# A change to a kernel

A Trainium2 kernel in raw Bass. Each change is traced through the code before it is run; then its result is given, and at the end why.

## The inputs

From the reference program:

~~~python
D_MODEL = 1024
BATCH = 1
SEQ = 256
DEPTH = 2
GRID_W = 64
CTX_LEN = 256
ATT_HEADS = 8
ATT_KV_HEADS = 2
ATT_HEAD_DIM = 64
ATT_GROUP = ATT_HEADS // ATT_KV_HEADS
WINDOW = 128
ATT_BLOCK = 128
ATT_SPAN = ATT_BLOCK + 2 * WINDOW
ROPE_THETA = 10000.0
ML_HEADS = 4
ML_QK_DIM = 64
ML_V_DIM = 128
ML_CHUNK = 64
ML_CONV = 5
GATE_CAP = 15.0
ATT_WIDTH = ATT_HEADS * ATT_HEAD_DIM
ATT_KV_WIDTH = ATT_KV_HEADS * ATT_HEAD_DIM
ML_QK_WIDTH = ML_HEADS * ML_QK_DIM
ML_WIDTH = ML_HEADS * ML_V_DIM
ML_GATES = 4 * ML_HEADS
MIX_WIDTH = ATT_WIDTH + ML_WIDTH
SPLIT_SIZES = (ATT_WIDTH, ATT_KV_WIDTH, ATT_KV_WIDTH, ML_QK_WIDTH, ML_QK_WIDTH, ML_WIDTH, ML_WIDTH, ML_GATES)
IN_WIDTH = ATT_WIDTH + 2 * ATT_KV_WIDTH + 2 * ML_QK_WIDTH + 2 * ML_WIDTH + ML_GATES
FFN_DIM = 2816
N_EXPERTS = 8
TOP_K = 2
EPS = 1e-6
HEAD_DIM = 64
N_MIX_HEADS = D_MODEL // HEAD_DIM
CONV_WIDTH = D_MODEL // 4
CONV_GROUPS = CONV_WIDTH // HEAD_DIM
RET_HEADS = (N_MIX_HEADS - CONV_GROUPS) // 2
def setup_inputs(seed=0):
    out = dict(first_inputs(seed))
    for name, value in second_inputs(seed + 1).items():
        if name != "x":
            out[name + "_2"] = value
    return out
def setup_inputs(seed=0):
    import zlib
    import numpy as np
    out = dict(_drawn_inputs(seed))
    spreads = {}
    factors = {'norm1_g': 3.488,
     'norm2_g': 3.143,
     'conv_b': 7.092,
     'attn_sink': 8.0,
     'g_att': 5.706,
     'g_ml': 7.583,
     'b_router': 8.0,
     'rel_bias_2': 5.198}
    for name, (base, spread) in spreads.items():
        noise = np.random.default_rng([zlib.crc32(name.encode()), seed]).standard_normal(out[name].shape)
        drawn = base * np.exp(spread * noise) if base else spread * noise
        out[name] = jnp.asarray(drawn.astype(out[name].dtype))
    for name, factor in factors.items():
        out[name] = (out[name] * factor).astype(out[name].dtype)
    return out
~~~

## The kernel

This version passes the check below. Parts that the changes do not touch are left out, as marked.

~~~python
import math
import numpy as np
import concourse.bass as bass
# ... lines 4 to 14 stand in the diff
NEG = -1.0e30
EPS = 1e-6
LN_EPS = 1e-5
ALPHA = (2.0 * 2) ** 0.25
def param_layout():
# ... lines 20 to 26 left out
    at, out = 0, {}
# ... lines 28 to 36 left out
    at, out = 0, {}
# ... lines 38 to 67 left out
    col = (t % 64).astype(np.float32)
# ... lines 69 to 121 left out
class Op:
    def __init__(self, fn, after, sem=None, val=0):
        self.fn, self.sem, self.val = fn, sem, val
        self.after = []
        self.marked = False
        self.case = None
        self.dma = sem is not None
# ... lines 129 to 136 left out
class Queue:
    def __init__(self, sem):
        self.sem, self.ops, self.pending = sem, [], []
    def do(self, fn, *after, case=None):
        op = Op(fn, after)
        op.case = case
        op.queue = id(self)
        op.wait(*self.pending)
        self.pending = []
        self.ops.append(op)
        return op
    def dma(self, fn, sem, val, *after):
        op = Op(fn, after, sem, val)
        op.wait(*self.pending)
        self.pending = []
# ... lines 152 to 159 left out
    def emit(self, e, wide_test=None):
        seen = {}
        at = 0
        while at < len(self.ops):
            case = self.ops[at].case
            end = at
            while end < len(self.ops) and self.ops[end].case == case:
                end += 1
            run = self.ops[at:end]
            at = end
            if case is None:
                self.emit_run(e, run, seen)
                continue
            other = dict(seen)
            with e.If(wide_test(e, case)):
                self.emit_run(e, run, other, True)
            with e.Else():
                self.emit_run(e, run, seen, False)
    def emit_run(self, e, run, seen, *form):
        for op in run:
            need = {}
            for a in op.after:
                k = id(a.sem)
# ... lines 183 to 194 left out
    last = {}
    for op in ops:
        last[op.queue] = op
# ... lines 198 to 200 left out
        self.n, self.used, self.load, self.last = n, 0, None, []
class Seg:
    def __init__(self, slot, off, w):
        self.slot, self.off, self.w = slot, off, w
# ... lines 205 to 208 left out
def build(nc, np_cols, nc_cols, finish_plan):
    ctx = ExitStack()
    plan = []
    stream = []
    with ctx:
        def sb(name, cols, dt=F32):
            return ctx.enter_context(nc.sbuf_tensor(name, [128, cols], dt))
        def sem(name):
            return ctx.enter_context(nc.semaphore(name))
        PE, DV, AC, GP, SP = (Queue(sem(f"s_{x}")) for x in ("pe", "dve", "act", "pool", "sp"))
        s_ring = [sem(f"s_ring{i}") for i in range(RING)]
# ... lines 220 to 231 left out
        CS = sb("consts", nc_cols)
        CB = sb("constb", 384, BF16)
        XT = sb("XT", 8 * 512)
        HT = sb("HT", 8 * 512)
        BIAS = sb("BIAS", 6 * 256)
# ... lines 237 to 246 stand in the diff
        def par(name, i=0, w=1, rows=128):
            o = players[name][0] + i
            return PR[0:rows, o:o + w]
        def con(name, i=0, w=None, rows=128):
            o, full = clay[name]
            w = full if w is None else w
            return CS[0:rows, o + i:o + i + w]
        def view(t, off, *dims):
            n = 1
            for d in dims:
                n *= d
            a = t[:, off:off + n]
            if len(dims) == 1:
                return a
            names = "abcd"[:len(dims)]
            return a.rearrange(f"p ({' '.join(names)}) -> p {' '.join(names)}",
# ... lines 263 to 269 stand in the diff
                dst = ring[:, (n % RING) * SLOT:(n % RING + 1) * SLOT]
                s.load = Op(lambda e, n=n, dst=dst: e.dma_start(dst, W["w"][n]), (),
                            s_ring[n % RING], 16 * (n // RING + 1))
# ... lines 273 to 279 stand in the diff
            w = g.w if w is None else w
            o = (g.slot.n % RING) * SLOT + g.off + c
            return ring[:, o:o + w]
        W = {}
        counts = {}
        free = [(b, []) for b in range(8)]
        def take():
            b, toks = free.pop(0)
            PE.pending += toks
            return b
        def give(b, *toks):
            free.append((b, list(toks)))
        def mm(out, lhsT, rhs, start, stop, *after, segs=()):
            op = PE.do(lambda e: e.matmul(out, lhsT, rhs, start=start, stop=stop,
                                          skip_group_check=True), *after)
            for g in segs:
                op.wait(g.slot.load)
                g.slot.last.append(op)
            return op
        def tr(out, in_, *after):
            return PE.do(lambda e: e.transpose(out, in_, con("I")), *after)
        def act(out, in_, func, *after, bias=0.0, scale=1.0, accum=None):
            if accum is None:
                return AC.do(lambda e: e.activation(out, in_, func, bias=bias, scale=scale), *after)
            return AC.do(lambda e: e.activation(out, in_, func, bias=bias, scale=scale, accum_out=accum),
                         *after)
        def copy(q, out, in_, *after):
            if q is AC:
                return AC.do(lambda e: e.copy(out, in_), *after)
            return q.do(lambda e: e.tensor_copy(out, in_), *after)
        def tt(out, a, b, op, *after, q=None):
            return (q or DV).do(lambda e: e.tensor_tensor(out, a, b, op), *after)
        def ts(out, a, s1, s2, op0, op1, *after, q=None):
            if s2 is None:
                return (q or DV).do(lambda e: e.tensor_scalar(out, a, s1, None, op0), *after)
            return (q or DV).do(lambda e: e.tensor_scalar(out, a, s1, s2, op0, op1), *after)
        def stt(out, a, s, b, op0, op1, *after):
            return DV.do(lambda e: e.scalar_tensor_tensor(out=out, in0=a, scalar=s, in1=b, op0=op0,
                                                          op1=op1), *after)
        def recip(out, a, *after):
            return DV.do(lambda e: e.reciprocal(out, a), *after)
        def barrier():
            last = [q.ops[-1] for q in (PE, DV, AC, GP) if q.ops]
            for q in (PE, DV, AC, GP):
                q.pending += last
        def load(i, dst, src):
            return AC.dma(lambda e: e.dma_start(dst, src), s_load[i], 16)
        loads = [load(0, PR[:, :], p_in), load(1, CS[:, 0:1024], c_in[:, 0:1024]),
                 load(2, XT[:, :], x_in), load(3, CS[:, 1024:], c_in[:, 1024:])]
# ... lines 329 to 402 left out
        SQ = view(arena, 17264, 2, 512)
        RS = view(arena, 18288, 512)
        sq_free = [None, None]
        def each(after, k):
            return after[k] if isinstance(after, list) and len(after) == 8 else after
        def stats(src, nblk, n, mat, eps, after=None, rs=None):
# ... lines 409 to 418 left out
        def adaln(l, name, shift, t0, after, mod_op):
# ... lines 420 to 423 left out
            for k in range(8):
                o = tt(H[:, k, t0:512], X[:, k, t0:512], RS[:, 0:n], ALU.mult, r)
                toks = []
                for c, (u, v) in ((0, (256, 512)), (1, (0, 256))):
                    if u < t0:
                        continue
                    toks.append(act(H[:, k, u:v], H[:, k, u:v], ACT.Identity, o, mod_op,
# ... lines 431 to 436 stand in the diff
            for k in range(nk):
                g = seg(key, idx, 128 * k, c0, M)
                op = mm(banks[b][0:M, 0:n], wap(g), rhs(k), k == 0, k == nk - 1,
                        after[k] if after else None, segs=[g])
            pump(pumping[0])
            return b, op
        def gemm_tok(key, idx, c0, w, lhs, toks, after=None):
# ... lines 444 to 476 left out
        x_ready = None
        for l in range(2):
# ... lines 479 to 488 left out
            KMZ = view(arena, 7680, 4, 512)
            V_M = view(arena, 9728, 4, 512)
            CP = view(arena, 11776, 4, 520)
            GR = view(arena, 13856, 512)
            TMP = view(arena, 14368, 2, 512)
            zero = GP.do(lambda e: e.memset(arena[:, 2048:4096], 0.0))
            zero2 = GP.do(lambda e: e.memset(arena[:, 7680:9728], 0.0))
            zero3 = GP.do(lambda e: e.memset(arena[:, 11776:13856], 0.0))
            xs = slice(256, 512)
            tmp_free = [None, None]
            def rope(dst, src_ready, q_ap, i, R, cos, sin, w=256):
                b = take()
                m = mm(banks[b][:, 0:w], con(R), q_ap, True, True, src_ready)
                a = tt(TMP[:, i % 2, 0:w], banks[b][:, 0:w], con(sin), ALU.mult, m, tmp_free[i % 2])
# ... lines 503 to 574 left out
            for j in range(4):
# ... lines 576 to 588 left out
                lo = 256 * s0
                bias = par(f"cb{l}", j)
                if j < 2:
                    conv_ready.append(act(QM[:, j, lo:512], cv[:, j, lo:512], ACT.Silu, o, bias=bias))
                else:
                    for r in (0, 64):
                        h = 2 * (j - 2) + r // 64
                        conv_ready.append(act(KMZ[r:r + 64, h, :], cv[r:r + 64, j, :], ACT.Silu, o, zero2,
                                              bias=par(f"cb{l}", j, 1)[r:r + 64, :]))
            barrier()
            AT = H
            PB = view(arena, 11776, 3, 512)
# ... lines 601 to 608 stand in the diff
                nk = 512 if c else 256
                b = take()
                q0 = 256 * c + 128 * qb
                j = 2 * (h // 4) + h % 2
                op = mm(banks[b][:, 0:nk], Q[:, h // 2, q0:q0 + 128], KZ[:, j, 0:nk], True, not c)
                if c:
                    lo = 384 if qb == 0 else 256
                    op = mm(banks[b][:, lo:lo + 128], IB, WM0 if qb == 0 else WM1, False, True)
                sc[i] = (b, op)
            def weights(i):
                h, c, qb = tiles[i]
# ... lines 620 to 657 left out
            barrier()
            ROW = view(arena, 0, 2, 512)
            LF = view(arena, 1024, 2, 512)
            BC = view(arena, 2048, 2, 512)
            MX = view(arena, 3072, 2, 512)
            MLN = view(arena, 11776, 2, 4, 512)[:, :, :, :]
            WD = view(arena, 15872, 2, 512)
            SWD = [view(arena, 0, 2048)]
            zr = GP.do(lambda e: e.memset(arena[:, 0:4096], 0.0))
            gates = []
            for gi, dst in ((0, ROW[0:4, 0, :]), (1, LF[0:4, 0, :]), (2, ROW[0:4, 1, :]), (3, LF[0:4, 1, :])):
                b = take()
                m = mm(banks[b][0:4, :], con("sel", 4 * gi, 4, 16), GR[0:16, :], True, True)
                o = copy(AC if gi % 2 else DV, dst, banks[b][0:4, :], m, zr)
# ... lines 672 to 805 left out
            barrier()
# ... lines 807 to 868 left out
            else:
# ... lines 870 to 908 left out
                mm(banks[b][0:1, 16:24], ones[:, 0:1], sel[:, 0, :], True, False)
                m = mm(banks[b][0:1, 16:24], ones[:, 0:1], sel[:, 1, :], False, True)
                pos = rt[:, 9]
                o = tt(pos, banks[b][:, 0:16].rearrange("p (t e) -> p t e", e=8), sel, ALU.mult, m, osel)
# ... lines 913 to 931 stand in the diff
                        b = take()
                        for k in range(4):
                            m = tr(banks[b][:, 128 * k:128 * k + 128],
                                   H[:, 4 * hf + k, 256 + 128 * tb:384 + 128 * tb], ht[4 * hf + k])
# ... lines 936 to 943 stand in the diff
                               opos, free_of["pk"])
                    bs = [take() for _ in range(4)]
                    outs = []
                    for d in range(8):
                        def go(e, wide, d=d):
                            n = 256 if wide else 128
                            dst = banks[bs[d // 2]][:, 256 * (d % 2):256 * (d % 2) + n]
                            for tb in range(2):
                                i = e.matmul(dst, HTOK[:, tb, 128 * d:128 * d + 128], PK[:, tb, 0:n],
                                             start=tb == 0, stop=tb == 1, skip_group_check=True)
# ... lines 954 to 962 stand in the diff
                def spread_ready(e_):
                    for tb in range(2):
                        o = ts(PW[:, tb, :], con("iota"), pos[:, tb, e_:e_ + 1], cw[:, tb, e_:e_ + 1],
                               ALU.is_equal, ALU.mult, opos, ocw, free_of["pw"])
                    b = take()
                    for sbk in range(2):
                        for tb in range(2):
                            dst = banks[b][:, 256 * sbk + 128 * tb:256 * sbk + 128 * tb + 128]
                            src = PW[:, tb, 128 * sbk:128 * sbk + 128]
                            m = PE.do(lambda e, wide, dst=dst, src=src: e.transpose(dst, src, con("I")), o,
                                      case=e_)
# ... lines 974 to 977 left out
                def spread(e_, ys, sc):
                    for q in range(4):
                        b = take()
                        def go(e, wide, q=q, b=b):
                            for d in (2 * q, 2 * q + 1):
                                dst = banks[b][:, 256 * (d % 2):256 * (d % 2) + 256]
                                for sbk in range(2 if wide else 1):
                                    i = e.matmul(dst, YS[:, sbk, 128 * d:128 * d + 128], SC[:, sbk, :],
                                                 start=sbk == 0, stop=sbk == (1 if wide else 0),
                                                 skip_group_check=True)
                            return i
                        m = PE.do(go, ys, sc, case=e_)
                        ya = YA[:, 2 * q:2 * q + 2, :]
                        src = banks[b][:, :].rearrange("p (d n) -> p d n", d=2)
                        if e_ == 0:
                            o = copy(DV, ya, src, m)
                        else:
                            o = tt(ya, ya, src, ALU.add, m)
# ... lines 996 to 1058 stand in the diff
                m = mm(banks[b][:, 0:256], con("M1024"), X[:, k, xs], k == 0, k == 7, after[k])
            mu = SQ[:, 1, 256:512]
            c = copy(DV, mu, banks[b][:, 0:256], m, sq_free[1])
# ... lines 1062 to 1069 left out
            give(b, o)
            o = recip(r, r, o)
            o = act(r, r, ACT.Sqrt, o)
# ... lines 1073 to 1079 stand in the diff
            RK = view(arena, 768, 6, 256)
            RV = view(arena, 2304, 2, 384)
            RG = view(arena, 3072, 3, 256)
# ... lines 1083 to 1087 left out
            ZC = view(arena, 7936, 2, 260)
            TMP = view(arena, 8456, 2, 256)
            RO = view(arena, 8968, 3, 256)
# ... lines 1091 to 1099 stand in the diff
            z3 = GP.do(lambda e: e.memset(arena[:, 7936:8456], 0.0))
            xr = lambda k: X[:, k, xs]
            xl = lambda k, tb: X[:, k, 256 + 128 * tb:384 + 128 * tb]
            key, ix = "w_in_2", (l,)
            tmp_free = [None, None]
            def rotary(dst, q_ap, ready, i):
                b = take()
                m = mm(banks[b][:, 0:256], con("R2"), q_ap, True, True, ready)
# ... lines 1108 to 1111 left out
                for d_, r0, r1 in dst:
                    toks.append(tt(d_, q_ap[r0:r1, :], TMP[r0:r1, i % 2, :], ALU.add, c))
                tmp_free[i % 2] = toks
# ... lines 1115 to 1127 stand in the diff
            qr, kr = [], []
            for m_ in range(3):
                qr.append(rotary([(RQ[:, m_, :], 0, 128)], RQ[:, m_, :], rq[m_], m_))
# ... lines 1131 to 1134 left out
            for part in range(3):
                for tb, b, op in gemm_tok(key, ix, 768 + 128 * part, 128, xl, range(2)):
                    c = copy(AC, RV[:, tb, 128 * part:128 * part + 128], banks[b][:, 0:128], op)
                    give(b, c)
# ... lines 1139 to 1154 stand in the diff
            for part in range(3):
                for tb, b, op in gemm_tok(key, ix, 2304 + 128 * part, 128, xl, range(2)):
# ... lines 1157 to 1173 stand in the diff
            CAT = view(HT, 0, 8, 256)
            for j in range(2):
                y = CAT[:, 6 + j, :]
                o = ts(y, ZC[:, j, 0:256], par(f"cw2{l}", 3 * j), None, ALU.mult, None)
# ... lines 1178 to 1181 left out
            for h in range(6):
                for s in range(2):
                    b = take()
                    lo = 128 * s
# ... lines 1186 to 1270 left out
            barrier()
            res = []
            for m_ in range(8):
                b, op = gemm("w_out_2", (l,), 128 * m_, lambda k: CAT[:, k, :], 256)
                o = stt(X[:, m_, xs], X[:, m_, xs], ALPHA, banks[b][:, 0:256], ALU.mult, ALU.add, op)
# ... lines 1276 to 1294 stand in the diff
                o = ts(y, AP_[:, i, 0:256], par(f"fcw{l}", 3 * m_), None, ALU.mult, None, c, ac_free[i])
                for j in range(1, 3):
# ... lines 1297 to 1313 stand in the diff
        nslots = len(stream)
        W["w"] = nc.dram_tensor("in_w", [nslots, 128, SLOT], F32, kind="ExternalInput").ap()
        for s in stream:
            if s.n >= RING:
                s.load.wait(last_of_each(stream[s.n - RING].last))
# ... lines 1319 to 1339 stand in the diff
            GP.emit(e)
    return plan, nslots
def pack_params(I):
# ... lines 1343 to 1377 left out
    I = {k: np.ascontiguousarray(v) for k, v in inputs.items()}
    nc = _bacc.Bacc("TRN2", target_bir_lowering=False, num_devices=1)
    plan, nslots = build(nc, param_layout()[1], const_layout()[1], None)
    Wd = np.zeros((nslots, 128, SLOT), np.float32)
    I["w_mod.T"] = I["w_mod"].transpose(0, 2, 1)
    for key, idx, r0, c0, w, n, off in plan:
# ... lines 1384 to 1393 left out
~~~

## The check

Each version is built for the chip and then run in the instruction-level simulator with its race detector on. The run must end, and the outputs must be finite and agree with the reference within bounds. A version can fail by a data race, a semaphore race, a deadlock, NaN or inf, wrong values, a read of memory that it has not written, or a refusal by the build. The simulator fills memory that was never written with NaN and refuses most reads of bytes that still belong to an earlier tile.

## Change 1, to the kernel above

~~~diff
--- before.py
+++ after.py
@@ -4,11 +4,14 @@
 from concourse import mybir
 from contextlib import ExitStack
 F32 = mybir.dt.float32
+F32R = mybir.dt.float32r
+UNITS = 3
+UNIT = 1024
 BF16 = mybir.dt.bfloat16
 ALU = mybir.AluOpType
 ACT = mybir.ActivationFunctionType
 AX = mybir.AxisListType
-RING = 6
+RING = 4
 SLOT = 2048
 FF = 2816
 NF = FF // 128
@@ -237,10 +240,11 @@
         MOD = sb("MOD", 192)
         MS = sb("MS", 64)
         small = sb("small", 256)
-        CROW = sb("CROW", 2048)
-        JUNK = sb("JUNK", 2048, BF16)
         CNT = sb("CNT", 8, mybir.dt.int32)
-        arena = sb("arena", 18800)
+        def share(*tensors):
+            with ExitStack() as part:
+                return [part.enter_context(nc.sbuf_tensor(n_, [128, w_], d_)) for n_, w_, d_ in tensors]
+        CROW, JUNK, arena = share(("CROW", 2048, F32), ("JUNK", 2048, BF16), ("arena", 18800, F32))
         banks = [ctx.enter_context(nc.psum_tensor(f"bank{i}", [128, 512], F32)) for i in range(8)]
         players, _ = param_layout()
         clay, _ = const_layout()
@@ -263,7 +267,7 @@
                                **{names[i]: dims[i] for i in range(len(dims))})
         X = view(XT, 0, 8, 512)
         H = view(HT, 0, 8, 512)
-        def seg(key, idx, r0, c0, w):
+        def seg(key, idx, r0, c0, w, parts=None):
             if not stream or stream[-1].used + w > SLOT:
                 s = Slot(len(stream))
                 n = s.n
@@ -273,7 +277,10 @@
                 stream.append(s)
             s = stream[-1]
             g = Seg(s, s.used, w)
-            plan.append((key, idx, r0, c0, w, s.n, s.used))
+            at = s.used
+            for r_, c_, w_ in parts or [(r0, c0, w)]:
+                plan.append((key, idx, r_, c_, w_, s.n, at))
+                at += w_
             s.used += w
             return g
         def wap(g, c=0, w=None):
@@ -431,6 +438,39 @@
                                     bias=md[:, 8 * shift + k, c:c + 1], scale=ms[:, k, c:c + 1]))
                 out.append(toks)
             return out
+        units = {}
+        def new_units(UH, UL):
+            units.update(hi=UH, lo=UL, n=0, free=[None] * UNITS)
+        def split(g, case=None):
+            u = units["n"] % UNITS
+            units["n"] += 1
+            hi = units["hi"][:, UNIT * u:UNIT * u + g.w]
+            lo = units["lo"][:, UNIT * u:UNIT * u + g.w]
+            raw, hi32 = wap(g), hi.bitcast(F32)
+            a = AC.do(lambda e, *f: e.copy(hi, raw), g.slot.load, units["free"][u], case=case)
+            b = DV.do(lambda e, *f: e.tensor_tensor(lo, raw, hi32, ALU.subtract), a, units["free"][u],
+                      case=case)
+            g.slot.last += [a, b]
+            return hi, lo, u, b
+        def split_rest(q, hi, lo, src, *after, case=None, form=None):
+            a = AC.do(lambda e, *f: e.copy(hi, src), *after, case=case)
+            b = DV.do(lambda e, *f: e.tensor_tensor(lo, src, hi.bitcast(F32), ALU.subtract), a, *after,
+                      case=case)
+            return b
+        def gemm_split(key, idx, c0, hi, lo, n, nk=8, after=None, bank=None, col=0):
+            b = take() if bank is None else bank
+            dst = banks[b][:, col:col + n]
+            for k0 in range(0, nk, 8):
+                ks = range(k0, min(k0 + 8, nk))
+                g = seg(key, idx, 0, 0, 128 * len(ks), [(128 * k, c0, 128) for k in ks])
+                wh, wl, u, ready = split(g)
+                for k in ks:
+                    c = slice(128 * (k - k0), 128 * (k - k0) + 128)
+                    mm(dst, wh[:, c], hi(k), k == 0, False, ready, after[k] if after else None)
+                    mm(dst, wh[:, c], lo(k), False, False)
+                    op = mm(dst, wl[:, c], hi(k), False, k == nk - 1)
+                units["free"][u] = op
+            return b, op
         pumping = [0]
         def gemm(key, idx, c0, rhs, n, nk=8, M=128, after=None):
             b = take()
@@ -601,8 +641,8 @@
             PT = view(arena, 14368, 2, 4, 256)
             pb_free = [None] * 3
             pt_free = [None, None]
-            units = ([(h, 0) for h in range(8)] if l == 0 else []) + [(h, 1) for h in range(8)]
-            tiles = [(h, c, qb) for h, c in units for qb in range(2)]
+            pairs = ([(h, 0) for h in range(8)] if l == 0 else []) + [(h, 1) for h in range(8)]
+            tiles = [(h, c, qb) for h, c in pairs for qb in range(2)]
             sc, sm, pt, ob_ = {}, {}, {}, {}
             def scores(i):
                 h, c, qb = tiles[i]
@@ -913,19 +953,23 @@
                 opos = ts(pos, pos, -1.0, None, ALU.add, None, o)
                 ocnt = copy(DV, CNT[0:1, :], banks[b][0:1, 16:24], m)
                 give(b, o, ocnt)
-                def load_counts(e):
-                    for i in range(8):
-                        counts[i] = e.value_load(CNT[0:1, i:i + 1], min_val=0, max_val=256)
-                PE.do(load_counts, ocnt)
-                HTOK = view(arena, 0, 2, 1024)
-                HG = view(arena, 2048, 8, 256)
-                G = view(arena, 4096, NF, 256)
-                YS = view(arena, 9728, 2, 1024)
-                YA = view(arena, 11776, 8, 256)
-                AS = view(arena, 13824, 2, 256)
-                PK = view(arena, 14336, 2, 256)
-                PW = view(arena, 14848, 2, 256)
-                SC = view(arena, 15360, 2, 256)
+                HTOK = None
+                UH, UL, HGh, HGl, Gh, Gl, HTK, ASx, GTx, PKx, PWx, SCx = share(
+                    ("UH1", UNITS * UNIT, F32R), ("UL1", UNITS * UNIT, F32R), ("HGh", 2048, F32R),
+                    ("HGl", 2048, F32R), ("Gh", NF * 256, F32R), ("Gl", NF * 256, F32R), ("HTK", 2048, F32),
+                    ("ASx", 1024, F32), ("GTx", 1024, F32), ("PKx", 512, F32), ("PWx", 512, F32),
+                    ("SCx", 512, F32))
+                barrier()
+                new_units(UH, UL)
+                HTOK = view(HTK, 0, 2, 1024)
+                HGh, HGl = view(HGh, 0, 8, 256), view(HGl, 0, 8, 256)
+                Gh, Gl = view(Gh, 0, NF, 256), view(Gl, 0, NF, 256)
+                AS, GT = view(ASx, 0, 2, 512), view(GTx, 0, 2, 512)
+                PK = view(PKx, 0, 2, 256)
+                PW = view(PWx, 0, 2, 256)
+                SC = view(SCx, 0, 2, 256)
+                YS = view(HT, 0, 2, 1024)
+                YA = view(HT, 2048, 8, 256)
                 htok = []
                 for tb in range(2):
                     for hf in range(2):
@@ -936,8 +980,14 @@
                         c = copy(AC if hf else DV, HTOK[:, tb, 512 * hf:512 * hf + 512], banks[b][:, :], m)
                         give(b, c)
                         htok.append(c)
+                barrier()
                 free_of = {"pk": None, "pw": None, "sc": None, "hg": None, "g": None, "ys": None}
-                as_free = [None, None]
+                def halves(q, fn, *after, case):
+                    def go(e, wide):
+                        if wide:
+                            fn(e, 1)
+                        return fn(e, 0)
+                    return q.do(go, *after, case=case)
                 def pick(e_):
                     for tb in range(2):
                         o = ts(PK[:, tb, :], con("iota"), pos[:, tb, e_:e_ + 1], None, ALU.is_equal, None,
@@ -954,9 +1004,16 @@
                             return i
                         m = PE.do(go, o, htok, case=e_)
                         if d % 2:
-                            c = copy(AC if d % 4 == 1 else DV, HG[:, d - 1:d + 1, :],
-                                     banks[bs[d // 2]][:, :].rearrange("p (d n) -> p d n", d=2), m, free_of["hg"])
-                            give(bs[d // 2], c)
+                            def part(ap, wide):
+                                return ap[:, :, 0:256 if wide else 128]
+                            src = banks[bs[d // 2]][:, :].rearrange("p (d n) -> p d n", d=2)
+                            hi, lo = HGh[:, d - 1:d + 1, :], HGl[:, d - 1:d + 1, :]
+                            a = AC.do(lambda e, wide, hi=hi, src=src: e.copy(part(hi, wide), part(src, wide)),
+                                      m, free_of["hg"], case=e_)
+                            c = DV.do(lambda e, wide, hi=hi, lo=lo, src=src: e.tensor_tensor(
+                                part(lo, wide), part(src, wide), part(hi, wide).bitcast(F32), ALU.subtract),
+                                a, m, free_of["hg"], case=e_)
+                            give(bs[d // 2], a, c)
                             outs += [c, c]
                     free_of["pk"] = m
                     return outs
@@ -996,63 +1053,154 @@
                         give(b, o)
                     free_of["ys"] = free_of["sc"] = m
                     return o
-                n = 0
+                chunks = [(512 * j, min(512, FF - 512 * j)) for j in range(6)]
+                gfree = {"as": None, "gt": None}
+                gready = [None] * NF
+                def up_unit(e_, key, c0, cw_, k0, nk_, bs):
+                    g = seg(key, (0, e_), 0, 0, cw_ * nk_, [(128 * k, c0, cw_) for k in range(k0, k0 + nk_)])
+                    wh, wl, u, ready = split(g, case=e_)
+                    def go(e, wide):
+                        for sbk in ((1, 0) if wide else (0,)):
+                            for k in range(k0, k0 + nk_):
+                                c = slice(cw_ * (k - k0), cw_ * (k - k0) + cw_)
+                                p = slice(128 * sbk, 128 * sbk + 128)
+                                dst = banks[bs[sbk]][:, 0:cw_]
+                                e.matmul(dst, HGh[:, k, p], wh[:, c], start=k == 0, stop=False,
+                                         skip_group_check=True)
+                                e.matmul(dst, HGh[:, k, p], wl[:, c], start=False, stop=False,
+                                         skip_group_check=True)
+                                i = e.matmul(dst, HGl[:, k, p], wh[:, c], start=False, stop=k == 7,
+                                             skip_group_check=True)
+                        return i
+                    op = PE.do(go, ready, hg, case=e_)
+                    units["free"][u] = op
+                    return op
+                def gate(e_, j, ab, op):
+                    c0, cw_ = chunks[j]
+                    s = halves(AC, lambda e, h: e.activation(AS[:, h, 0:cw_], banks[ab[h]][:, 0:cw_], ACT.Silu,
+                                                             bias=0.0, scale=1.0),
+                               op, gfree["as"], case=e_)
+                    o = halves(DV, lambda e, h: e.tensor_tensor(GT[:, h, 0:cw_], AS[:, h, 0:cw_],
+                                                                banks[ab[2 + h]][:, 0:cw_], ALU.mult),
+                               s, op, gfree["gt"], case=e_)
+                    gfree["as"] = o
+                    for b in ab[:2]:
+                        give(b, s)
+                    for b in ab[2:]:
+                        give(b, o)
+                    return o
+                def turn(e_, j, o):
+                    c0, cw_ = chunks[j]
+                    nb_ = cw_ // 128
+                    bs = [take(), take()]
+                    def trs(e, h):
+                        for q in range(nb_):
+                            i = e.transpose(banks[bs[h]][:, 128 * q:128 * q + 128],
+                                            GT[:, h, 128 * q:128 * q + 128], con("I"))
+                        return i
+                    m = halves(PE, trs, o, case=e_)
+                    gfree["gt"] = m
+                    f0 = c0 // 128
+                    def src(h):
+                        return banks[bs[h]][:, 0:cw_].rearrange("p (q n) -> p q n", n=128)
+                    def dst(G_, h):
+                        return G_[:, f0:f0 + nb_, 128 * h:128 * h + 128]
+                    a = halves(AC, lambda e, h: e.copy(dst(Gh, h), src(h)), m, free_of["g"], case=e_)
+                    c = halves(DV, lambda e, h: e.tensor_tensor(dst(Gl, h), src(h), dst(Gh, h).bitcast(F32),
+                                                                ALU.subtract), a, m, free_of["g"], case=e_)
+                    for b in bs:
+                        give(b, a, c)
+                    for f in range(f0, f0 + nb_):
+                        gready[f] = [a, c]
+                def down_unit(e_, k, yb):
+                    g = seg("exp_w2", (0, e_), 128 * k, 0, 1024)
+                    wh, wl, u, ready = split(g, case=e_)
+                    def go(e, wide):
+                        for sbk in ((1, 0) if wide else (0,)):
+                            for hf in range(2):
+                                dst = banks[yb[2 * sbk + hf]][:, :]
+                                p = slice(128 * sbk, 128 * sbk + 128)
+                                c = slice(512 * hf, 512 * hf + 512)
+                                e.matmul(dst, Gh[:, k, p], wh[:, c], start=k == 0, stop=False,
+                                         skip_group_check=True)
+                                e.matmul(dst, Gh[:, k, p], wl[:, c], start=False, stop=False,
+                                         skip_group_check=True)
+                                i = e.matmul(dst, Gl[:, k, p], wh[:, c], start=False, stop=k == NF - 1,
+                                             skip_group_check=True)
+                        return i
+                    op = PE.do(go, gready[k], ready, case=e_)
+                    units["free"][u] = op
+                    return op
+                for q in (PE, DV, AC):
+                    def load_counts(e, q=q):
+                        for i in range(8):
+                            counts[id(q), i] = e.value_load(CNT[0:1, i:i + 1], min_val=0, max_val=256)
+                    q.do(load_counts, ocnt)
                 late = None
                 hg = pick(0)
                 for e_ in range(8):
-                    gt = []
-                    for m in range(NF):
-                        ba = take()
-                        for key, c0 in (("exp_w1", 0), ("exp_w3", 256)):
-                            for k in range(8):
-                                g = seg(key, (0, e_), 128 * k, 128 * m, 128)
-                                def go(e, wide, ba=ba, c0=c0, g=g, k=k):
-                                    w = 256 if wide else 128
-                                    return e.matmul(banks[ba][:, c0:c0 + w], wap(g), HG[:, k, 0:w],
-                                                    start=k == 0, stop=k == 7, skip_group_check=True)
-                                op = PE.do(go, hg[k], g.slot.load, case=e_)
-                                g.slot.last.append(op)
-                        s = act(AS[:, n % 2, :], banks[ba][:, 0:256], ACT.Silu, op, as_free[n % 2])
-                        o = tt(G[:, m, :], AS[:, n % 2, :], banks[ba][:, 256:512], ALU.mult, s, op,
-                               free_of["g"])
-                        give(ba, o)
-                        as_free[n % 2] = o
-                        gt.append(o)
-                        n += 1
-                        if m == 3 and late is not None:
-                            last_add = late()
-                            late = None
-                    free_of["hg"] = op
+                    before = None
+                    for j, (c0, cw_) in enumerate(chunks):
+                        ab = [take() for _ in range(4)]
+                        n_un = 4 if cw_ == 512 else 2
+                        ops = []
+                        for w_i, key in enumerate(("exp_w1", "exp_w3")):
+                            for q in range(n_un):
+                                nk_ = 8 // n_un
+                                ops.append(up_unit(e_, key, c0, cw_, nk_ * q, nk_, ab[2 * w_i:2 * w_i + 2]))
+                                step = w_i * n_un + q
+                                if step == 0 and before is not None:
+                                    before = (before[0], gate(e_, *before))
+                                if step == 2 and before is not None:
+                                    turn(e_, before[0], before[1])
+                                if j == 1 and step == 4 and late is not None:
+                                    last_add = late()
+                                    late = None
+                        before = (j, ab, ops[-1])
+                    free_of["hg"] = ops[-1]
+                    tail = gate(e_, *before)
                     sc = spread_ready(e_)
                     if e_ < 7:
                         hg = pick(e_ + 1)
-                    yb = [take() for _ in range(4)]
+                    yb = None
                     for k in range(NF):
-                        g = seg("exp_w2", (0, e_), 128 * k, 0, 1024)
-                        def go(e, wide, g=g, k=k, yb=yb, G=G):
-                            for sbk in ((1, 0) if wide else (0,)):
-                                for hf in range(2):
-                                    i = e.matmul(banks[yb[2 * sbk + hf]][:, :],
-                                                 G[:, k, 128 * sbk:128 * sbk + 128], wap(g, 512 * hf, 512),
-                                                 start=k == 0, stop=k == NF - 1, skip_group_check=True)
-                            return i
-                        op = PE.do(go, gt[k], g.slot.load, case=e_)
-                        g.slot.last.append(op)
+                        if k == 0:
+                            yb = [take() for _ in range(4)]
+                        if k == 3:
+                            turn(e_, 5, tail)
+                        op = down_unit(e_, k, yb)
                     free_of["g"] = op
-                    ys = []
-                    for i in range(4):
-                        c = copy(AC if i % 2 else DV, YS[:, i // 2, 512 * (i % 2):512 * (i % 2) + 512],
-                                 banks[yb[i]][:, :], op, free_of["ys"])
-                        give(yb[i], c)
-                        ys.append(c)
-                    late = lambda e_=e_, ys=ys, sc=sc: spread(e_, ys, sc)
+                    ys = halves(AC, lambda e, h, yb=yb: e.copy(YS[:, h, 0:512], banks[yb[2 * h]][:, :]), op,
+                                free_of["ys"], case=e_)
+                    ys2 = halves(DV, lambda e, h, yb=yb: e.tensor_copy(YS[:, h, 512:1024],
+                                                                      banks[yb[2 * h + 1]][:, :]), op,
+                                 free_of["ys"], case=e_)
+                    give(yb[0], ys)
+                    give(yb[1], ys2)
+                    give(yb[2], ys)
+                    give(yb[3], ys2)
+                    late = lambda e_=e_, ys=[ys, ys2], sc=sc: spread(e_, ys, sc)
                 last_add = late()
                 x_ready = [stt(X[:, m, xs], YA[:, m, :], md[:, 40 + m, 0:1], X[:, m, xs], ALU.mult, ALU.add,
                                last_add) for m in range(8)]
         xs = slice(256, 512)
+        UH, UL, XHt, XLt, tail_ = share(("UH2", UNITS * UNIT, F32R), ("UL2", UNITS * UNIT, F32R),
+                                        ("XH", 2048, F32R), ("XL", 2048, F32R), ("arena2", 17700, F32))
+        keep = [("k0", UNITS * UNIT, F32R), ("k1", UNITS * UNIT, F32R), ("k2", 2048, F32R), ("k3", 2048, F32R)]
+        barrier()
+        new_units(UH, UL)
+        XH, XL = view(XHt, 0, 8, 256), view(XLt, 0, 8, 256)
+        arena = tail_
+        SQ, RS = view(tail_, 16136, 2, 512), view(tail_, 17160, 512)
         r = stats(lambda k: X[:, k, xs], 8, 256, con("M1024"), EPS, x_ready)
-        x_ready = [stt(X[:, k, xs], X[:, k, xs], par("fg", k), RS[:, 0:256], ALU.mult, ALU.mult, r)
-                   for k in range(8)]
+        x_ready = []
+        def split_x(k, op):
+            a = copy(AC, XH[:, k, :], X[:, k, xs], op)
+            return [tt(XL[:, k, :], X[:, k, xs], XH[:, k, :].bitcast(F32), ALU.subtract, a), a]
+        for k in range(8):
+            o = stt(X[:, k, xs], X[:, k, xs], par("fg", k), RS[:, 0:256], ALU.mult, ALU.mult, r)
+            x_ready.append([o, split_x(k, o)])
+        xh, xl_ = (lambda k: XH[:, k, :]), (lambda k: XL[:, k, :])
         def layer_norm(gname, bname, after):
             b = take()
             for k in range(8):
@@ -1073,7 +1221,8 @@
             out = []
             for k in range(8):
                 o2 = stt(X[:, k, xs], X[:, k, xs], par(gname, k), r, ALU.mult, ALU.mult, o)
-                out.append(act(X[:, k, xs], X[:, k, xs], ACT.Identity, o2, bias=par(bname, k)))
+                o2 = act(X[:, k, xs], X[:, k, xs], ACT.Identity, o2, bias=par(bname, k))
+                out.append([o2, split_x(k, o2)])
             return out
         for l in range(2):
             RQ = view(arena, 0, 3, 256)
@@ -1091,9 +1240,9 @@
             PB = view(arena, 9736, 3, 256)
             PT = view(arena, 10504, 2, 2, 256)
             SWR = view(arena, 11528, 6, 2, 256)
-            SS = view(arena, 14600, 3, 256)
-            TK = view(arena, 15368, 3, 256)
-            RR = view(arena, 16136, 3, 256)
+            TK = view(arena, 14600, 3, 256)
+            SS = TK
+            RR = view(arena, 15368, 3, 256)
             GP.pending += [PE.ops[-1]]
             z1 = GP.do(lambda e: e.memset(arena[:, 768:2304], 0.0))
             z2 = GP.do(lambda e: e.memset(arena[:, 4608:6144], 0.0))
@@ -1115,13 +1264,13 @@
                 return toks
             rq = []
             for m_ in range(3):
-                b, op = gemm(key, ix, 128 * m_, xr, 256, after=x_ready)
+                b, op = gemm_split(key, ix, 128 * m_, xh, xl_, 256, after=x_ready)
                 c = copy(AC, RQ[:, m_, :], banks[b][:, 0:256], op)
                 give(b, c)
                 rq.append(c)
             rk = []
             for m_ in range(3):
-                b, op = gemm(key, ix, 384 + 128 * m_, xr, 256)
+                b, op = gemm_split(key, ix, 384 + 128 * m_, xh, xl_, 256, after=x_ready)
                 c = copy(AC, TK[:, m_, :], banks[b][:, 0:256], op)
                 give(b, c)
                 rk.append(c)
@@ -1139,16 +1288,16 @@
                     rv.append(c)
             rg = []
             for m_ in range(3):
-                b, op = gemm(key, ix, 1152 + 128 * m_, xr, 256)
+                b, op = gemm_split(key, ix, 1152 + 128 * m_, xh, xl_, 256, after=x_ready)
                 c = act(RG[:, m_, :], banks[b][:, 0:256], ACT.Silu, op)
                 give(b, c)
                 rg.append(c)
             for m_ in range(3):
-                b, op = gemm(key, ix, 1536 + 128 * m_, xr, 256)
+                b, op = gemm_split(key, ix, 1536 + 128 * m_, xh, xl_, 256, after=x_ready)
                 c = copy(DV, MQ[:, m_, :], banks[b][:, 0:256], op)
                 give(b, c)
             for m_ in range(3):
-                b, op = gemm(key, ix, 1920 + 128 * m_, xr, 256)
+                b, op = gemm_split(key, ix, 1920 + 128 * m_, xh, xl_, 256, after=x_ready)
                 c1 = copy(DV, MK[0:64, 2 * m_, :], banks[b][0:64, 0:256], op, z2)
                 c2 = copy(DV, MK[64:128, 2 * m_ + 1, :], banks[b][64:128, 0:256], op, z2)
                 give(b, c1, c2)
@@ -1157,17 +1306,17 @@
                     c = copy(DV, MV[:, tb, 128 * part:128 * part + 128], banks[b][:, 0:128], op)
                     give(b, c)
             for m_ in range(2):
-                b, op = gemm(key, ix, 2688 + 128 * m_, xr, 256)
+                b, op = gemm_split(key, ix, 2688 + 128 * m_, xh, xl_, 256, after=x_ready)
                 c = copy(AC, CBb[:, m_, :], banks[b][:, 0:256], op)
                 give(b, c)
             ccs = []
             for m_ in range(2):
-                b, op = gemm(key, ix, 2944 + 128 * m_, xr, 256)
+                b, op = gemm_split(key, ix, 2944 + 128 * m_, xh, xl_, 256, after=x_ready)
                 c = copy(AC, CC[:, m_, :], banks[b][:, 0:256], op)
                 give(b, c)
                 ccs.append(c)
             for m_ in range(2):
-                b, op = gemm(key, ix, 3200 + 128 * m_, xr, 256)
+                b, op = gemm_split(key, ix, 3200 + 128 * m_, xh, xl_, 256, after=x_ready)
                 c = tt(ZC[:, m_, 2:258], CC[:, m_, :], banks[b][:, 0:256], ALU.mult, op, ccs[m_], z3)
                 give(b, c)
             barrier()
@@ -1276,19 +1425,24 @@
                 give(b, o)
                 res.append(o)
             x_ready = layer_norm(f"l1g{l}", f"l1b{l}", res)
-            G = view(arena, 0, NF, 256)
-            AP_ = view(arena, 5632, 2, 258)
-            AC_ = view(arena, 6148, 2, 256)
-            zp = GP.do(lambda e: e.memset(arena[:, 5632:6148], 0.0), PE.ops[-1])
+            nm_ = f"_{l}"
+            _, _, _, _, Gh2, Gl2, CV, TL = share(*[(a_ + nm_, b_, c_) for a_, b_, c_ in keep],
+                                               ("Gh2" + nm_, NF * 256, F32R), ("Gl2" + nm_, NF * 256, F32R),
+                                               ("CV" + nm_, 2624, F32), ("TL" + nm_, 1, F32))
+            Gh2, Gl2 = view(Gh2, 0, NF, 256), view(Gl2, 0, NF, 256)
+            AP_ = view(CV, 0, 2, 258)
+            AC_ = view(CV, 520, 2, 256)
+            SQ, RS = view(CV, 1032, 2, 512), view(CV, 2056, 512)
+            sync_ = [PE.ops[-1], DV.ops[-1], AC.ops[-1]]
+            for q in (PE, DV, AC, GP):
+                q.pending += sync_
+            zp = GP.do(lambda e: e.memset(CV[:, 0:516], 0.0))
             ap_free = [None, None]
             ac_free = [None, None]
             gt = []
             for m_ in range(NF):
-                b = take()
-                for c0, f0 in ((0, 0), (256, FF)):
-                    for k in range(8):
-                        g = seg("w_up_2", (l,), 128 * k, f0 + 128 * m_, 128)
-                        op = mm(banks[b][:, c0:c0 + 256], wap(g), X[:, k, xs], k == 0, k == 7, x_ready[k], segs=[g])
+                b, op = gemm_split("w_up_2", (l,), 128 * m_, xh, xl_, 256, after=x_ready)
+                b, op = gemm_split("w_up_2", (l,), FF + 128 * m_, xh, xl_, 256, bank=b, col=256)
                 i = m_ % 2
                 c = copy(AC, AP_[:, i, 2:258], banks[b][:, 0:256], op, zp, ap_free[i])
                 y = AC_[:, i, :]
@@ -1297,17 +1451,23 @@
                     o = stt(y, AP_[:, i, j:j + 256], par(f"fcw{l}", 3 * m_ + j), y, ALU.mult, ALU.add, o)
                 ap_free[i] = o
                 s = act(y, y, ACT.Gelu, o)
-                o = tt(G[:, m_, :], y, banks[b][:, 256:512], ALU.mult, s)
+                o = tt(y, y, banks[b][:, 256:512], ALU.mult, s)
                 give(b, o)
+                a = copy(AC, Gh2[:, m_, :], y, o)
+                o = tt(Gl2[:, m_, :], y, Gh2[:, m_, :].bitcast(F32), ALU.subtract, a)
                 ac_free[i] = o
-                gt.append(o)
+                gt.append([o, a])
             res = []
             for m_ in range(8):
-                b, op = gemm("w_down_2", (l,), 128 * m_, lambda k: G[:, k, :], 256, nk=NF, after=gt)
+                b, op = gemm_split("w_down_2", (l,), 128 * m_, lambda k: Gh2[:, k, :],
+                                   lambda k: Gl2[:, k, :], 256, nk=NF, after=gt)
                 o = stt(X[:, m_, xs], X[:, m_, xs], ALPHA, banks[b][:, 0:256], ALU.mult, ALU.add, op)
                 give(b, o)
                 res.append(o)
             x_ready = layer_norm(f"l2g{l}", f"l2b{l}", res)
+            barrier()
+            SQ, RS = view(tail_, 16136, 2, 512), view(tail_, 17160, 512)
+            sq_free[:] = [None, None]
         out_v = out_d.rearrange("p (k t) -> p k t", k=8)
         AC.dma(lambda e: e.dma_start(out_v, X[:, :, xs]), s_out, 16, x_ready)
         stored = AC.ops[-1]
@@ -1319,21 +1479,21 @@
             SP.ops.append(s.load)
         for q in (PE, DV, AC, GP, SP):
             q.number()
+        def more_than_half(q):
+            return lambda e, case: counts[id(q), case] > 128
         block = ctx.enter_context(nc.Block())
         @block.sync
         def _(e):
             SP.emit(e)
         @block.tensor
         def _(e):
-            def more_than_half(e, case):
-                return counts[case] > 128
-            PE.emit(e, more_than_half)
+            PE.emit(e, more_than_half(PE))
         @block.vector
         def _(e):
-            DV.emit(e)
+            DV.emit(e, more_than_half(DV))
         @block.scalar
         def _(e):
-            AC.emit(e)
+            AC.emit(e, more_than_half(AC))
             e.wait_ge(s_out, 16)
         @block.gpsimd
         def _(e):
~~~

### Trace

1. Hunks in order.
- Header: `F32R`, `UNITS = 3` and `UNIT = 1024` are added; `RING` goes from 6 to 4.
- `share` allocates tensors and releases them at once. `CROW`, `JUNK` and `arena` come from it.
- `seg` takes `parts`, giving several plan entries per segment.
- `split`, `split_rest` and `gemm_split` add hi/lo float32r pairs in three units.
- `units` is renamed `pairs` in attention.
- Expert block: new shared tensors, and `YS`/`YA` move into `HT`. The gate/up/down path becomes token-major with `halves` cases on PE, DVE and ACT.
- Tail: a third `share` (`UH2`, `UL2`, `XH`, `XL`, `arena2`), then `arena = tail_`. `SQ`/`RS` are rebound and `split_x` is added.
- Second loop: `gemm` becomes `gemm_split`, `SS = TK`, `RR` moves to 15368. The FFN gets its own `share`.
- Emit: the wide test is made per queue.

2. Space. Known per-partition bytes outside the shared region are ring 32768, CB 768, XT 16384, HT 16384, BIAS 6144, MOD 768, MS 256, small 1024 and CNT 32, in all 74528. The largest share is the third: 3072+3072+2048+2048+17700 = 27940 columns, 111760 bytes. The sum is 186288. The old sum on the same basis was 90912 + 87488 = 178400. `PR`, `CS` and other allocations are left out or have unprinted widths, so the total cannot be formed against about 208 KiB.

3. Ring of 4. `s.load.wait(last_of_each(stream[s.n - RING].last))` and the `n % RING` slots both scale with RING. `split` adds its ACT and DVE readers to `g.slot.last`, so a slot is reloaded only after both. Slot 4 waits for slot 0's readers. This closes.

4. Units. For unit u, `split` waits on `units["free"][u]`, the last PE reader. In `gemm_split` that is the last product, `wl` times `hi(k)`, and the Trainium skill's TensorE page says matmuls complete in program order. For nk=22 the parts are 8, 8 and 6 blocks, or 1024, 1024 and 768 columns, all within UNIT. This closes.

5. Expert widths. Five chunks are 512 wide and the last is 256. With `n_un = 4`, each unit is 2 × 512 = 1024 columns; with 2, it is 4 × 256 = 1024. Banks: four for `ab`, up to four for the previous chunk, whose gate gives its banks back after step 0; `turn` then takes two. Eight banks are enough in the printed order.

6. Operands. `hi` and `wh` are float32r on both matmul sides. ACT and DVE write them in SBUF, and DVE's subtraction reads at most one PSUM tensor. No illegal operand appears.

7. Rebinding. `arena = tail_` stands in `build`, the same scope as the first `arena`. Which lines read the name late? `Queue.do` only appends `fn`; emission happens in the block functions after all building. `GP.do(lambda e: e.memset(arena[:, 2048:4096], 0.0))` has no default argument holding `arena`, so it reads the cell at emission. By then `arena` is `arena2`. The `view(arena, ...)` calls, by contrast, ran immediately and keep the old tensor.

8. Where do those memsets land? Each share is released before the next, so both start at the same base on a stack allocation. Old `arena` starts at 8192+4096 = 12288 bytes. `arena2` starts at 10240 × 4 = 40960 bytes. The shift is 28672 bytes, or 7168 columns. In old-arena columns:
- `zero` 2048:4096 becomes 9216:11264.
- `zero2` 7680:9728 becomes 14848:16896.
- `zero3` 11776:13856 becomes 18944:21024.
- `zr` 0:4096 becomes 7168:11264.

9. What do the moved writes hit? `V_M` is 9728:11776, so `zero` covers its first 1536 columns. `TMP` is 14368:15392; its second half, 14880:15392, lies inside `zero2`. The first use is `a = tt(TMP[:, i % 2, 0:w], banks[b][:, 0:w], con(sin), ALU.mult, m, tmp_free[i % 2])`. For i=0 it writes 14368:14624, clear of the memset. For i=1 it writes 14880:15136, inside it. Its waits are `m` and `tmp_free[1]`, which is None. `m` waits on `src_ready`, a projection result. No printed wait leads from that DVE write to `zero2` on GpSimd; the printed waiter on `zero2` is the ACT write of `KMZ` in the later convolution.

10. Could a hidden dependency order them? The rope calls and projection copies are left out. Before the change neither `TMP` nor `V_M` lay under any of these memsets, so nothing there had to wait for `zero2`. GpSimd and DVE are separate queues, so program order gives nothing.

11. What else is lost? `KMZ` rows outside `r:r + 64` relied on `zero2` for zeros and now get none. In layer 0 they may hold fill NaN. `zr` now zeroes 7168:11264, which covers `KMZ` and most of `V_M` after they were filled. Its copies into `ROW` wait on `zr` but find their own neighbouring rows uncleared. These faults act on every schedule, later than the rope.

12. Remaining places. `z1`, `z2` and `z3` use `arena` in the second loop, where `tail_` is intended, so they are right. The last `RR` ends at 16136, where `SQ` begins. `SS = TK` shares bytes whose uses are partly unseen. FFN `CV` views end at 2568 of 2624, and the `zp` memset names `CV`; it is late-bound across two layers, so layer 0's memset writes through layer 1's tensor, though each layer's share has the same widths and so the same address.

13. Forecast. The late-bound `arena` displaces the first loop's memsets; correct output is not credible. The earliest consequence is an unordered overlap: GpSimd's moved `zero2` against DVE's write of `TMP[:, 1]`. NaN or unwritten reads through `KMZ`, and wrong values through `zr`, come afterwards and are the nearest alternatives. A data race is expected first.

Verdict before the run: it fails with a data race (chance of passing: 4 in 100).

### Result

The version failed with a data race.

~~~text
RaceCondition: Single-core race (core 0)
WRITE(arena) without proper synchronization with prior op WRITE(arena2) which is Pool instruction #6, but this WRITE is only synchronized with Pool instructions through #4.
Prior Instruction I-34070 :  PL Memset out=[dt.float32@arena2_set+7680:[[17700, 128], [1, 2048]]] mode=Const constant=0  update:S[s_pool]++1
Current Instruction I-29081 : ACT TensorCopy wait:S[s_pe]>=21 out=[dt.float32@arena_set+15392:[[18800, 128], [1, 512]]] in=[dt.float32@bank6_set:[[512, 128], [1, 512]]]  update:S[s_act]++1
~~~

## Trying a fix

Steps 7 and 8 found this. Pool #6 is `zero2`, printed as `arena2_set+7680`, hence old columns 14848:16896; the ACT copy writes `arena_set+15392`, 512 wide, inside them, ordered only through Pool #4. Each memset must keep its build-time tensor; `zp` has the same slip with `CV`.

~~~diff
--- before.py
+++ after.py
@@ -532,7 +532,7 @@
             GR = view(arena, 13856, 512)
             TMP = view(arena, 14368, 2, 512)
-            zero = GP.do(lambda e: e.memset(arena[:, 2048:4096], 0.0))
-            zero2 = GP.do(lambda e: e.memset(arena[:, 7680:9728], 0.0))
-            zero3 = GP.do(lambda e: e.memset(arena[:, 11776:13856], 0.0))
+            zero = GP.do(lambda e, a=arena: e.memset(a[:, 2048:4096], 0.0))
+            zero2 = GP.do(lambda e, a=arena: e.memset(a[:, 7680:9728], 0.0))
+            zero3 = GP.do(lambda e, a=arena: e.memset(a[:, 11776:13856], 0.0))
             xs = slice(256, 512)
             tmp_free = [None, None]
@@ -704,5 +704,5 @@
             WD = view(arena, 15872, 2, 512)
             SWD = [view(arena, 0, 2048)]
-            zr = GP.do(lambda e: e.memset(arena[:, 0:4096], 0.0))
+            zr = GP.do(lambda e, a=arena: e.memset(a[:, 0:4096], 0.0))
             gates = []
             for gi, dst in ((0, ROW[0:4, 0, :]), (1, LF[0:4, 0, :]), (2, ROW[0:4, 1, :]), (3, LF[0:4, 1, :])):
@@ -1437,5 +1437,5 @@
             for q in (PE, DV, AC, GP):
                 q.pending += sync_
-            zp = GP.do(lambda e: e.memset(CV[:, 0:516], 0.0))
+            zp = GP.do(lambda e, a=CV: e.memset(a[:, 0:516], 0.0))
             ap_free = [None, None]
             ac_free = [None, None]
~~~

The defaults are evaluated when each operation is recorded, so the four memsets return to the columns that their waiters expect, and `zp` names its own layer's tensor. No wait, count or byte of space changes. The remaining risks are a left-out lambda that also names `arena` late, and a fault in the expert block or the split path that the first stop hid. The printed barriers and view bounds there close, so a pass is more likely than not. Chance of passing: 73 in 100.

The patched version passed the check.

The run confirms that the late lookup was the fault; the patched version was not run on a chip. It cures the fault: the memsets clear their intended columns again, no wait is added, and nothing of the change is given up. The `CV` edit keeps the same address and was not tested alone. `z1`, `z2` and `z3` still read `arena` late and are right only while `tail_` is its last binding; they merit the same default.

## Why change 1 failed

The deciding rule is Python's: a lambda looks up an enclosing name when it runs, while a default argument is evaluated when the lambda is made. Before the change the stored memsets were safe because `arena` was bound once.

A chip would be harmed: `KMZ` loses most of its intended clearing, and the Trainium skill's overview says unsynchronised engine accesses to one memory are a real hazard. Not run on a chip.

The trace in hindsight. The forecast was right, and steps 7 and 8 decided it: the late-bound `arena` and the shift of 7168 columns.

Step 13 is false in "GpSimd's moved `zero2` against DVE's write of `TMP[:, 1]`" as the earliest consequence: the reported write is an ACT copy that begins just past `TMP`, which ends at 15392. The buffer's name is not printed.

Step 11 is false in "now get none": the moved `zero`, 9216:11264, covers `KMZ` block 3, 9216:9728.

Step 10 leaned on left-out copies; the message settles that an unordered pair exists, though not for `TMP`. In the patched version the `KMZ` clearing and `zr` are back in place. Its pass also settles the space doubt of step 2 for the build.

To carry over. When a change rebinds a name in a builder that stores lambdas and emits later, check every stored lambda that reads the name: slices taken inside it move to the new tensor, while views taken outside stay on the old one.
